# A change to a kernel

A Trainium2 kernel in raw Bass. Each change is traced through the code before it is run; then its result is given, and at the end why.

## The inputs

From the reference program:

~~~python
D_MODEL = 1024
BATCH = 1
SEQ = 1024
DEPTH = 1
DEC_BATCH = 8
DEC_SEQ = 1
PAST_LEN = 4096
PAGE_SIZE = 128
ATTN_WIDTH = D_MODEL // 2
POOL_WIDTH = D_MODEL - ATTN_WIDTH
N_HEADS = 8
HEAD_DIM = ATTN_WIDTH // N_HEADS
POOL_WINDOWS = (2, 4, 8, 16)
N_POOL_GROUPS = len(POOL_WINDOWS)
POOL_GROUP_DIM = POOL_WIDTH // N_POOL_GROUPS
POOL_STATE_LEN = max(POOL_WINDOWS) - 1
D_FF = -(-8 * D_MODEL // 768) * 256
IN_COLS = 3 * ATTN_WIDTH + N_HEADS + POOL_WIDTH
QBLOCK = 128
DEEPNORM_ALPHA = (2.0 * DEPTH) ** 0.25
DEEPNORM_BETA = (8.0 * DEPTH) ** -0.25
LN_EPS = 1e-5
NEG_INF = -1e30
kernel_name = "hymba_fox_poolformer_deepnorm_step"
~~~

The reference program's inputs, by name, type and shape:

~~~text
x_prompt: float32 [1, 1024, 1024]
x_sample: float32 [8, 1, 1024]
cache_k: float32 [1, 320, 128, 8, 64]
cache_v: float32 [1, 320, 128, 8, 64]
cache_logf: float32 [1, 320, 128, 8]
state_pool: float32 [1, 8, 15, 512]
page_table: int32 [8, 32]
w_in: float32 [1, 1024, 2056]
b_f: float32 [1, 8]
w_pool: float32 [1, 4, 128, 128]
pool_scale: float32 [1, 512]
w_o: float32 [1, 1024, 1024]
ln1_g: float32 [1, 1024]
ln1_b: float32 [1, 1024]
w_gate: float32 [1, 1024, 2816]
w_up: float32 [1, 1024, 2816]
w_down: float32 [1, 2816, 1024]
ln2_g: float32 [1, 1024]
ln2_b: float32 [1, 1024]
~~~

## The kernel

This version passes the check below. Parts that the changes do not touch are left out, as marked.

~~~python
from contextlib import ExitStack
import numpy as np
import concourse.bass as bass
from concourse import mybir
F32 = mybir.dt.float32
F32R = mybir.dt.float32r
I32 = mybir.dt.int32
U32 = mybir.dt.uint32
ALU = mybir.AluOpType
ACT = mybir.ActivationFunctionType
AX = mybir.AxisListType
P = 128
D = 1024
KC = D // P
ROWS = 1024
RT = ROWS // P
NB = 8
H = 8
HD = 64
AW = H * HD
PAIRS = H // 2
STEPS = 2 * RT
GROUPS = 4
# ... lines 24 to 42 left out
WS = 3
# ... lines 44 to 49 left out
TILES = list(range(3 * PAIRS)) + [3 * PAIRS + g for g in reversed(range(GROUPS))]
CATORDER = (0, 1, 2, 7, 6, 5, 3, 4)
SLOTS = PAIRS * STEPS
def product_steps():
    share = [RT + 4 - s % RT for s in range(STEPS) for _ in range(2)]
    chunks, last = {}, {}
    for p in range(PAIRS):
        positions = range(3 * p + 3, 3 * p + 6) if p + 1 < PAIRS else range(3 * PAIRS, NWT)
        steps = [(n, m, k) for n in positions for m in range(3) for k in range(KC)]
        at = 0
        for c in range(2 * STEPS):
            to = len(steps) * sum(share[:c + 1]) // sum(share)
            chunks[p, c] = steps[at:to]
            for n, m, k in steps[at:to]:
                last[n] = STEPS * p + c // 2
            at = to
    return chunks, last
CHUNKS, LASTSLOT = product_steps()
ENTRY = {n + WS: x for n, x in LASTSLOT.items() if n + WS < NWT}
# ... lines 69 to 89 left out
OINDEX = {ic: n for n, ic in enumerate(OUTPUT)}
# ... lines 91 to 108 left out
def sample_steps():
# ... lines 110 to 114 left out
    units = {step: TSTART + SPAN_S * n // (len(order) - 1) + 3 * (n >= parts("GU", 0)) for n, step in enumerate(order)}
# ... lines 116 to 125 left out
TINDEX = {step: n for n, step in enumerate(STREAM)}
# ... lines 127 to 142 left out
WTILE = {(kind, f): e for e, (kind, f, _) in enumerate(WORDER)}
class Chain:
    def __init__(self, eng, sem):
        self.eng, self.sem, self.n = eng, sem, 0
# ... lines 147 to 150 left out
def numbered(names):
    return {name: n for n, name in enumerate(names)}
def build(nc, t):
    ctx = ExitStack()
    with ctx:
        def sb(name, shape, dt=F32):
            return ctx.enter_context(nc.sbuf_tensor(name, shape, dt))
        def sem(name):
            return ctx.enter_context(nc.semaphore(name))
        XH = sb("XH", [P, KC, XW], F32R)
        XL = sb("XL", [P, KC, XW], F32R)
        WR = sb("WR", [P, WS, D])
        WH = sb("WH", [P, WS, D], F32R)
        WL = sb("WL", [P, WS, D], F32R)
        R2 = sb("R2", [P, 6, D], F32R)
        ACC = sb("ACC", [P, RT, D])
# ... lines 167 to 170 left out
        blkmask = sb("blkmask_sb", [P, H])
        gumask = sb("gumask_sb", [P, 2 * NB])
        QB = sb("QB", [P, AW])
        SC = sb("SC", [P, NPAGE, H])
        PR = sb("PR", [P, NPAGE, H])
# ... lines 176 to 179 left out
        wfH = sb("wfH", [P, KC, H], F32R)
        wfL = sb("wfL", [P, KC, H], F32R)
        bfc = sb("bfc", [H, 1])
        psc = sb("psc", [P, GROUPS])
        ones = sb("ones", [P, P])
# ... lines 185 to 213 left out
        def tile_slot(n):
            return (n + 2) % WS
        def output_bank(n):
            return PSM[:, n % 4, 0:OCW]
        def output_weights(m):
            if m == 2:
                lo = [WH[:, 2, :], WL[:, 2, :]]
                hi = [R2[:, 4, :], R2[:, 5, :]]
            else:
                part = (WH, WL) if m in (0, 3) else (R2, R2)
                at = 2 * (m in (1, 4))
                hi = [part[0][:, r, :] for r in range(2)]
                lo = [part[1][:, at + r, :] for r in range(2)]
# ... lines 227 to 229 left out
        def raw_weight(e):
            return (e + 2) % WS
        def weight_slot(kind, f):
            if kind == "D":
                return (WH[:, 2, :], WL[:, 2, :]) if f % 2 == 0 else (R2[:, 4, :], R2[:, 5, :])
            n = "GU".index(kind)
            return WH[:, n, :], WL[:, n, :]
# ... lines 237 to 243 left out
        xs_raw, wf_raw = sc[:, 2 * KC * NB:3 * KC * NB], sc[:, 3 * KC * NB:]
# ... lines 245 to 250 left out
        VST = AR[:, 8 * D:9 * D]
        KN = AR[:, 9 * D:10 * D]
        VN = [ACC[:, 5, :], AR[:, 7 * D:8 * D]]
        QX = ACC[:, 6, :]
        KX = [ACC[:, 7, :], ACC[:, 4, :]]
# ... lines 256 to 260 left out
        scanmask = VN[1]
        cum = PR[:].rearrange("p t h -> p (t h)")[:, 0:P]
        SST = sc[:, 0:NWT * NB].rearrange("p (j b) -> p j b", b=NB)
        KE_SLOTS = [ACC[:, 2, :], ACC[:, 3, :], WR[:, 2, :], WR[:, 1, :]]
        EARLY_SCORES = [PR[:], PDN[:].rearrange("p a q n -> p (a q n)").rearrange("p (t h) -> p t h", h=H)]
        WIN_AT = (8 * D + 8, 9 * D + 16)
        SN = AR[0:NB, 2 * D:2 * D + NWT * P]
        UN = WR[0:STATE, 2, AW:D]
        PROD = WR[32:32 + NB, 2, AW:D]
        XR = AR[:, 4 * D:8 * D].rearrange("p (i n) -> p i n", i=HRT)
        WP = QB[:].rearrange("p (g n) -> p g n", g=GROUPS)
        STT = WR[0:NB * STATE, 2, 0:AW]
# ... lines 273 to 280 left out
        def raw_product(n, m):
            kind, p = n % 3, n // 3
            dst = ACC[:, TILES[n] - 3 * PAIRS + GROUPS, :] if n >= 3 * PAIRS else (QX, KX[p % 2], VST)[kind]
            return dst[:, m * TH:min((m + 1) * TH, ROWS)]
# ... lines 285 to 293 left out
        LG2, LB2 = WR[:, 0, :], WR[:, 1, :]
# ... lines 295 to 313 left out
        U = numbered(order + [("w", 0)])
# ... lines 315 to 319 left out
        def raw_slot(e):
            return e % WS if e < KC + 2 * WS else 0
        def raw_count(e):
            return 16 * sum(raw_slot(n) == raw_slot(e) for n in range(e + 1))
        def x_entered(k):
            return 1 if k == 0 else k + 2
        xswf_ld, small_ld, raw_ld = sem("xswf_ld"), sem("small_ld"), [sem(f"raw_ld{n}") for n in range(WS)]
        consts, cons_hi = sem("consts"), sem("cons_hi")
        small_hi, small_lo = sem("small_hi"), sem("small_lo")
        ent_hi, ent_lo = sem("ent_hi"), sem("ent_lo")
        s_full, s_free, pt_full, pt_free, o_full, o_free = (
            sem(n) for n in ("s_full", "s_free", "pt_full", "pt_free", "o_full", "o_free"))
        tb_full, tb_free = sem("tb_full"), sem("tb_free")
        ob_full, ob_free = sem("ob_full"), sem("ob_free")
        dve_chain, pool_chain = sem("dve_chain"), sem("pool_chain")
# ... lines 335 to 341 stand in the diff
        mix_ld, stt_ld, sn_st = sem("mix_ld"), sem("stt_ld"), sem("sn_st")
        sd_done, lnew_done = sem("sd_done"), sem("lnew_done")
        cat_hi, cat_lo = sem("cat_hi"), sem("cat_lo")
        wo_ld, wo_hi, wo_lo = sem("wo_ld"), sem("wo_hi"), sem("wo_lo")
        x_ld, ln1_ld, qb_ld, gb_ld, vs_ld, vs_zero = (sem(n) for n in ("x_ld", "ln1_ld", "qb_ld", "gb_ld", "vs_ld", "vs_zero"))
        n1_var, n1_sd, n1_rs, n1_b, x1_hi, n1_alpha = (sem("n1_" + n) for n in ("var", "sd", "rs", "b", "hi", "alpha"))
        xr_ld = sem("xr_ld")
        ffn_ld = [sem(f"ffn_ld{n}") for n in range(WS)]
        ffn_hi, ffn_lo = sem("ffn_hi"), sem("ffn_lo")
        g_full, u_full, d_full, d_free = sem("g_full"), sem("u_full"), sem("d_full"), sem("d_free")
        silu_done, gu_done, hh_done, hl_done = sem("silu_done"), sem("gu_done"), sem("hh_done"), sem("hl_done")
        k_ld = [sem(f"k_ld{n}") for n in range(KS)]
# ... lines 354 to 364 left out
        e_ld, e_cs, e_gs, e_g1, e_sum, e_var, e_sd, e_rs, e_x1, e_t, e_xt, e_vec_ld = (
            sem("e_" + n) for n in ("ld", "cs", "gs", "g1", "sum", "var", "sd", "rs", "x1", "t", "xt", "vec_ld"))
        e_silu, e_hid, e_y, e_st = (sem("e_" + n) for n in ("silu", "hid", "y", "st"))
        block = ctx.enter_context(nc.Block())
        @block.sync
        def _(sp):
            def pages(n, ring, slot, cache, done, used=None, count=None):
                many = CH if ring is VR else KP
                numbers = [sp.value_load(page[0:1, bass.ds(n * many + j, 1)], min_val=0, max_val=POOL_PAGES - 1)
                           for j in range(many)]
                if used is not None:
                    sp.wait_ge(used, count)
# ... lines 377 to 384 stand in the diff
                    sp.wait_ge(ent_lo, before + 1)
                if e == 1 or e > KC:
                    src = t["w_in"][TILES[0 if e == 1 else e - KC]]
                else:
                    src = t["xT"][:, max(0, e - 1), :]
# ... lines 390 to 398 stand in the diff
            def query_weights(p):
                if p == 0:
                    sp.wait_ge(ent_lo, KC + WS + 1)
                elif p == 1:
                    sp.wait_ge(ent_lo, KC + 2 * WS)
                elif p == 2:
                    sp.wait_ge(qw_used, 1)
                else:
                    sp.wait_ge(ob_full, O["q", 0] + 1)
                sp.dma_start(KE_SLOTS[2 + p % 2], t["w_in"][3 * p]).then_inc(qw_ld[p % 2], 16)
            def early_keys(n):
                if n >= KE:
# ... lines 411 to 420 left out
            for e in range(WS, KC + 2 * WS):
                entry(e)
# ... lines 423 to 426 left out
            entry(KC + 2 * WS)
            query_weights(1)
            sp.wait_ge(cons_hi, 2)
            for dst, src in ((RC, t["rcnt"]), (SEL, t["sel"])):
                sp.dma_start(dst, src).then_inc(mix_ld, 16)
            query_weights(2)
            query_weights(3)
            for x, p, s in slots():
                if x == 6:
                    sp.wait_ge(tb_full, T["g", 1] + 1)
# ... lines 437 to 445 left out
                for n in range(2 * WS + 1, NWT):
                    if ENTRY[n - 1] + 2 == x:
                        entry(KC + n)
# ... lines 449 to 465 left out
            def output_load_raw(m):
                if m >= 1:
                    sp.wait_ge(wo_lo, m)
                sp.dma_start(WR[:, 0:2, :].rearrange("p a n -> p (a n)"), t["w_o4"][OCHUNK[m]]).then_inc(wo_ld, 16)
# ... lines 470 to 474 left out
            def weight_tile(e):
                kind, f, _ = WORDER[e]
                if e >= WS:
                    sp.wait_ge(ffn_lo, e - WS + 1)
                sp.dma_start(WR[:, raw_weight(e), :], weight_source(kind, f)).then_inc(ffn_ld[raw_weight(e)], 16)
            sp.wait_ge(ent_lo, KC + NWT)
# ... lines 481 to 485 left out
            for i in range(HRT):
                if i == 2:
                    sp.wait_ge(tb_full, T["ct", PAIRS - 1] + 1)
# ... lines 489 to 533 left out
            for u in range(LAST):
                b, o = divmod(u, WIN)
                for e in range(WS, len(WORDER)):
                    if WORDER[e - WS][2] + 3 == u:
# ... lines 538 to 588 left out
                else:
                    sp.wait_ge(n2_last, 1)
                sp.dma_start(t["y_p"][i * P:(i + 1) * P, :], ACC[:, i, :]).then_inc(y_st, 16)
            sp.wait_ge(y_st, 16 * RT)
            sp.wait_ge(e_st, 16)
            sp.wait_ge(misc_st, 16 * 4)
            sp.wait_ge(sn_st, 16 * 3)
            sp.wait_ge(kn_st, 16 * PAIRS)
            sp.wait_ge(vn_st, 16 * PAIRS)
        @block.gpsimd
        def _(pool):
            link = Chain(pool, pool_chain)
# ... lines 601 to 608 stand in the diff
                                        ).then_inc(logf_ld, 16)
            pool.dma_start(t["p_s"][:, 0:STATE - 1, :], t["state3"][:, 1:STATE, :]).then_inc(misc_st, 16)
            pool.wait_ge(f_done, 2)
            pool.dma_start(negF_d, fnf[:, 0:ROWS]).then_inc(negF_st, 16)
            pool.wait_ge(ob_free, O["ft"] + 1)
            pool.dma_start(t["f_p"].rearrange("(i p) h -> p i h", p=P), f_rows).then_inc(misc_st, 16)
            pool.dma_start(t["f_s"], f_new[:]).then_inc(misc_st, 16)
            def multiply(n):
                b, c = divmod(n, NKP)
                if n < EARLY:
                    pool.wait_ge(ke_ld[n % KE], 16 * KP * (n // KE + 1))
                    keys = KE_SLOTS[n % KE]
# ... lines 621 to 629 left out
            def entry_rest(n):
                e = KC + n
                pool.wait_ge(ent_hi, e + 1)
                pool.wait_ge(ent_lo, e)
                hi, lo = WH[:, tile_slot(n), :], WL[:, tile_slot(n), :]
                pool.tensor_tensor(lo, WR[:, raw_slot(e), :], hi.bitcast(F32), ALU.subtract).then_inc(ent_lo, 1)
            for x, p, s in slots():
# ... lines 637 to 644 left out
                for n in range(2 * WS, NWT):
# ... lines 646 to 652 left out
            for at in WIN_AT:
                pool.memset(AR[:, at - 8:at], 0.0).then_inc(pads, 1)
            pool.wait_ge(pads, 2)
            for g in reversed(range(GROUPS)):
                n = NWT - 1 - g
                pool.wait_ge(pt_free, 3 * n + 3)
                if g + 1 < GROUPS:
                    pool.wait_ge(s_full, U["w", g + 1] + 1)
                u = ACC[:, GROUPS + g, :]
                pool.tensor_copy(UT[:, g, 0:STATE], u[:, ROWS - STATE:]).then_inc(u_tail, 1)
                at = WIN_AT[0]
                link(pool.tensor_copy(AR[:, at:at + 1], u[:, 0:1]))
                ins = pool.tensor_tensor(AR[:, at + 1:at + ROWS], u[:, 1:], u[:, 0:ROWS - 1], ALU.add)
                for n in range(1, g + 1):
                    link(ins)
                    src, dst = WIN_AT[(n + 1) % 2], WIN_AT[n % 2]
                    ins = pool.tensor_tensor(AR[:, dst:dst + ROWS], AR[:, src:src + ROWS],
                                             AR[:, src - 2 ** n:src + ROWS - 2 ** n], ALU.add)
# ... lines 671 to 675 left out
            for c, dst in ((1, t["k_s"]), (2, t["v_s"])):
                pool.dma_start(dst.rearrange("b (p n) -> b p n", p=PAIRS), qkv[:, c]).then_inc(sn_st, 16)
            pool.dma_start(t["p_s"][:, STATE - 1, :], SN[:, 3 * PAIRS * P:]).then_inc(sn_st, 16)
            def rest(e):
# ... lines 680 to 682 left out
                pool.tensor_tensor(lo, WR[:, raw_weight(e), :], hi.bitcast(F32), ALU.subtract).then_inc(ffn_lo, 1)
# ... lines 684 to 702 left out
        def _(act):
            def entry_hi(e):
                act.wait_ge(raw_ld[raw_slot(e)], raw_count(e))
                if e == 1 or e > KC:
                    n = 0 if e == 1 else e - KC
                    if n >= WS:
                        act.wait_ge(pt_full, 3 * (n - WS) + 3)
                    dst = WH[:, tile_slot(n), :]
                else:
                    dst = XH[:, max(0, e - 1), 0:ROWS]
                act.copy(dst, WR[:, raw_slot(e), :]).then_inc(ent_hi, 1)
            def keep(n, m):
                act.wait_ge(pt_full, 3 * n + m + 1)
                if n == 0:
                    act.wait_ge(small_lo, 2)
                elif 3 <= n < 3 * PAIRS:
# ... lines 719 to 721 left out
                    elif kind == 2:
                        act.wait_ge(tb_full, T["vn", p - 1] + 1)
                    elif p >= 2:
                        act.wait_ge(conv_lo, 6 * (p - 2) + 6)
                        act.wait_ge(tb_full, T["kn", p - 2] + 1)
                elif n >= 3 * PAIRS:
                    g = TILES[n] - 3 * PAIRS
                    if g == 0:
                        act.wait_ge(tb_full, T["kn", PAIRS - 1] + 1)
# ... lines 731 to 739 left out
            def query_hi(p, hh):
                a = slice(64 * hh, 64 * hh + 64)
                act.wait_ge(pt_free, 9 * p + 3)
                if p >= 1:
                    act.wait_ge(s_full, U["s", STEPS * (p - 1) + RT * hh + RT - 1] + 1)
                act.copy(R2[a, 3 * hh, :], QX[a, :]).then_inc(conv_hi, 1)
            def key_hi(p, hh, n):
                a, b = slice(64 * hh, 64 * hh + 64), slice(64 - 64 * hh, 128 - 64 * hh)
                act.wait_ge(pt_free, 9 * p + 6)
                if p >= 1:
                    act.wait_ge(s_full, U["s", STEPS * (p - 1) + RT * hh + RT - 1] + 1)
                act.copy(R2[(a, b)[n], 3 * hh + 1, :], KX[p % 2][a, :]).then_inc(conv_hi, 1)
            def store_rows(kind, p):
                act.wait_ge(tb_free, T[kind, p] + 1)
                src, dst, stored = (KN, t["k_p"], kn_st) if kind == "kn" else (VN[p % 2], t["v_p"], vn_st)
                act.dma_start(dst[:, p * P:(p + 1) * P].rearrange("(i q) n -> q i n", q=P),
                              src.rearrange("q (i n) -> q i n", i=RT)).then_inc(stored, 16)
            def key_rows(p):
                act.wait_ge(tb_full, T["kn", p] + 1)
# ... lines 759 to 762 left out
            def keep_pair(p):
                act.wait_ge(tb_full, T["ct", p] + 1)
# ... lines 765 to 769 left out
            def output_hi(m):
# ... lines 771 to 773 left out
                elif m < 3:
                    act.wait_ge(pt_full, 3 * NWT)
                    act.wait_ge(s_full, U["s", SLOTS - 1] + 1)
                else:
                    act.wait_ge(o_full, OINDEX[(HRT - 1, 0) if m == 3 else (RT - 1, 1)] + 1)
                hi = (WH[:, 0:2, :], R2[:, 0:2, :], R2[:, 4:6, :], WH[:, 0:2, :], R2[:, 0:2, :])[m]
                act.copy(hi, WR[:, 0:2, :]).then_inc(wo_hi, 1)
            def cat_rows_hi(half, k):
                act.wait_ge(pt_full, 3 * NWT)
                if k < PAIRS:
                    act.wait_ge(tb_free, T["ct", k] + 1)
                else:
                    act.wait_ge(s_free, U["w", k - GROUPS] + 1)
                hc = slice(half * HALF, (half + 1) * HALF)
                act.copy(XH[:, k, hc], ACC[:, k, hc]).then_inc(cat_hi, 1)
# ... lines 789 to 797 stand in the diff
                keep(0, m)
            act.wait_ge(f_z, 1)
            act.activation(fb, fa, ACT.Exp, scale=-1.0).then_inc(f_t, 1)
            query_hi(0, 0)
            act.wait_ge(f_u, 1)
            act.activation(fa, fnf, ACT.Ln).then_inc(f_l, 1)
            for m in range(3):
                keep(1, m)
            key_hi(0, 0, 0)
            key_hi(0, 0, 1)
            query_hi(0, 1)
            key_hi(0, 1, 0)
            key_hi(0, 1, 1)
            entry_hi(KC + WS)
# ... lines 812 to 814 left out
            entry_hi(KC + WS + 1)
            entry_hi(KC + WS + 2)
            for x, p, s in slots():
# ... lines 818 to 834 left out
                if 0 <= v < SLOTS and v % 2:
                    w = (v % RT + 1) * P
                    act.wait_ge(tb_full, T["t", v] + 1)
# ... lines 838 to 853 left out
                for n in range(2 * WS, NWT):
                    if ENTRY[n] == x:
                        entry_hi(KC + n)
# ... lines 857 to 867 left out
            def tile_hi(e):
                kind, f, _ = WORDER[e]
                act.wait_ge(ffn_ld[raw_weight(e)], 16 * (e // WS + 1))
# ... lines 871 to 880 left out
                act.copy(weight_slot(kind, f)[0], WR[:, raw_weight(e), :]).then_inc(ffn_hi, 1)
# ... lines 882 to 884 left out
            def rows_hi(v):
                act.wait_ge(tb_full, T["x1", v] + 1)
# ... lines 887 to 983 left out
        def _(pe):
# ... lines 985 to 996 left out
            PARTS = ((0, 0), (0, 1), (1, 0))
            def product_step(n, m, k):
                w, x = (WH, WL), (XH, XL)
                if k == 0:
                    pe.wait_ge(ent_lo, entered(n))
                    if n >= 1:
                        pe.wait_ge(pt_free, 3 * n + m - 2)
                for a, b in PARTS:
                    ins = pe.matmul(third(n, m), w[a][:, tile_slot(n), k * P:(k + 1) * P], x[b][:, k, m * TH:(m + 1) * TH],
                                    start=(k == 0 and (a, b) == PARTS[0]), stop=(k == KC - 1 and (a, b) == PARTS[-1]))
                if k == KC - 1:
                    ins.then_inc(pt_full, 1)
            def product(n):
                for m in range(3):
                    for k in range(KC):
                        product_step(n, m, k)
            def turn(src, n=RT):
                for i in range(n):
                    ins = pe.transpose(TB[:, i * P:(i + 1) * P], src(i), ident[:])
# ... lines 1016 to 1034 stand in the diff
                pe.transpose(ob[:, i * H:(i + 1) * H], fz[:, i * P:(i + 1) * P], ident[0:H, 0:H])
            pe.transpose(ob[0:NB, RT * H:(RT + 1) * H], fz[:, ROWS:FRW], ident[0:H, 0:H]).then_inc(ob_full, 1)
            product(2)
            claim_tb(T["kn", 0])
            pe.wait_ge(pt_free, 6)
            turn(lambda i: KX[0][:, i * P:(i + 1) * P]).then_inc(tb_full, 1)
            pe.wait_ge(cons_hi, 2)
            def scores(x, p, s):
                hh, i = s // RT, s % RT
                if i == 0:
                    pe.wait_ge(conv_hi, 6 * p + 3 * hh + 3)
                    pe.wait_ge(conv_lo, 6 * p + 3 * hh + 3)
                ps, w = claim(U["s", x]), (i + 1) * P
# ... lines 1048 to 1056 left out
                ins.then_inc(s_full, 1)
# ... lines 1058 to 1068 left out
            def turn_pair(p):
                claim_tb(T["ct", p])
                pe.wait_ge(ob_free, O["pv", STEPS * p + STEPS - 1] + 1)
                turn(lambda i: AO[:, i * P:(i + 1) * P]).then_inc(tb_full, 1)
            def mixer(g):
                pe.wait_ge(d_done, GROUPS - g)
                ps, at = claim(U["w", g]), window(g)
                pe.wait_ge(mix_ld, 16 * 3)
                for half in range(2):
                    hc = slice(half * HALF, (half + 1) * HALF)
                    ins = pe.matmul(ps[:, hc], WP[:, g, :], AR[:, at + half * HALF:at + (half + 1) * HALF],
                                    start=True, stop=True)
                ins.then_inc(s_full, 1)
            def sample_queries(m):
                ob = claim_ob(O["q", m])
                for p in (2 * m, 2 * m + 1):
                    pe.wait_ge(qw_ld[p % 2], 16 * (p // 2 + 1))
                    for k in range(KC):
                        ins = pe.matmul(ob[0:NB, (p % 2) * P:(p % 2 + 1) * P], xs_raw[:, k * NB:(k + 1) * NB],
                                        KE_SLOTS[2 + p % 2][:, k * P:(k + 1) * P], start=(k == 0), stop=(k == KC - 1))
                    ins.then_inc(ob_full if p % 2 else qw_used, 1)
            for x, p, s in slots():
# ... lines 1091 to 1094 left out
                if x == 2:
                    pe.wait_ge(suf_scan, 2)
                    ob = claim_ob(O["c"])
                    for m in range(2):
                        ins = pe.matmul(ob[:, m * H:(m + 1) * H], cum, suftot[:, m, :], start=True, stop=True)
                    ins.then_inc(ob_full, 1)
                if x in (4, 5):
                    pe.wait_ge(ob_free, O["c"] + 1)
                    claim_tb(T["g", x - 4])
                    turn(lambda h: LS[:, x - 4, h * P:(h + 1) * P]).then_inc(tb_full, 1)
                if s == 1 and p < PAIRS:
                    claim_tb(T["vn", p])
                    pe.wait_ge(pt_free, 9 * p + 9)
                    turn(lambda i: VST[:, i * P:(i + 1) * P]).then_inc(tb_full, 1)
                if s == 2 and p >= 1:
                    turn_pair(p - 1)
                if s == 11 and p + 1 < PAIRS:
                    claim_tb(T["kn", p + 1])
                    pe.wait_ge(pt_free, 9 * p + 15)
                    turn(lambda i: KX[(p + 1) % 2][:, i * P:(i + 1) * P]).then_inc(tb_full, 1)
# ... lines 1115 to 1118 left out
                if 0 <= v < SLOTS:
                    claim_tb(T["t", v])
                    pe.wait_ge(e_done, v + 1)
                    turn(lambda i: L[v % 2][:, i * P:(i + 1) * P], n=v % RT + 1).then_inc(tb_full, 1)
# ... lines 1123 to 1129 left out
            def turn_sample(m):
# ... lines 1131 to 1134 left out
                ins.then_inc(tb_full, 1)
# ... lines 1136 to 1147 left out
            ins.then_inc(tb_full, 1)
# ... lines 1149 to 1155 left out
            def rows_turn(v):
                claim_tb(T["x1", v])
                pe.wait_ge(n1_b, v + 1)
                turn(lambda k: ACC[:, v, k * P:(k + 1) * P]).then_inc(tb_full, 1)
# ... lines 1160 to 1162 left out
            for n, (i, c) in enumerate(OUTPUT):
# ... lines 1164 to 1170 left out
                for r, k in enumerate(CATORDER):
# ... lines 1172 to 1175 left out
                    for at, (a, b) in enumerate(PARTS):
                        ins = pe.matmul(output_bank(n), (XH, XL)[a][:, k, i * P:(i + 1) * P], wo[b][k // 4][:, k % 4, :],
                                        start=(r == 0 and at == 0), stop=(r == KC - 1 and at == 2))
# ... lines 1179 to 1191 left out
            def first_unit(u):
# ... lines 1193 to 1202 left out
                for k in (2 * (n % 4), 2 * (n % 4) + 1):
                    for at, (a, b) in enumerate(PARTS):
                        ins = pe.matmul(PSM[:, bank, :], (hi, lo)[a][:, k * P:(k + 1) * P],
                                        (XH, XL)[b][:, k, half * HALF:(half + 1) * HALF],
                                        start=(k == 0 and at == 0), stop=(k == KC - 1 and at == 2))
                if half == 1 and n % 4 == 3:
                    ins.then_inc(g_full if kind == "G" else u_full, 1)
            def product_unit(kind, f, k):
# ... lines 1211 to 1221 left out
                for n, (a, b) in enumerate(PARTS):
# ... lines 1223 to 1228 left out
            def down_unit(j, n):
# ... lines 1230 to 1237 left out
                for r in range(PAIR):
                    w = weight_slot("D", 2 * j + r)
                    for m, (a, b) in enumerate(PARTS):
# ... lines 1241 to 1244 left out
            def spread_maximum(b):
                pe.wait_ge(m_dg, b + 1)
                pe.matmul(PSM[:, 7, 0:H], ones[0:H, :], dg[:], start=True, stop=True).then_inc(m_b, 1)
            def denominator(b):
                pe.wait_ge(m_sum, b * 2 + 2)
                pe.matmul(PSM[:, 7, 16:17], PD[:].rearrange("p a n -> p (a n)"), ones[:, 0:1], start=True, stop=False)
                pe.matmul(PSM[:, 7, 16:17], PND[:].rearrange("p a n -> p (a n)"), ones[:, 0:1],
# ... lines 1252 to 1261 left out
            def to_columns(b):
                pe.wait_ge(am_done, b + 1)
                pe.wait_ge(den_inv, b + 1)
                for c in range(AW // P):
                    ins = pe.matmul(PSM[:, 7, 32 + c:33 + c], AM[:, c * P:(c + 1) * P], ones[:, 0:1], start=True, stop=True)
# ... lines 1267 to 1317 left out
            def sample_sum(g):
                pe.wait_ge(e_gs, g + 1)
                for i in range(min(4, FT - 4 * g)):
                    ins = pe.matmul(PSM[:, 7, 2 * NB * i:2 * NB * (i + 1)], gu_s[:, i * P:(i + 1) * P], gumask[:],
                                    start=True, stop=True)
                ins.then_inc(e_sum, 1)
            def sample(u):
                if u in SUMS:
                    sample_sum(SUMS.index(u))
                for step, at in SUNIT.items():
                    if at == u:
# ... lines 1329 to 1352 left out
        def _(dve):
            link = Chain(dve, dve_chain)
            def entry_lo(e):
                dve.wait_ge(ent_hi, e + 1)
                if e == 1 or e > KC:
                    n = 0 if e == 1 else e - KC
                    hi, lo = WH[:, tile_slot(n), :], WL[:, tile_slot(n), :]
                else:
                    hi, lo = (part[:, max(0, e - 1), 0:ROWS] for part in (XH, XL))
                dve.tensor_tensor(lo, WR[:, raw_slot(e), :], hi.bitcast(F32), ALU.subtract).then_inc(ent_lo, 1)
            def query_lo(p, hh):
                a, b = slice(64 * hh, 64 * hh + 64), slice(64 - 64 * hh, 128 - 64 * hh)
                dve.wait_ge(conv_hi, 6 * p + 3 * hh + 1)
                dve.tensor_tensor(R2[b, 3 * hh, :], QX[a, :], R2[a, 3 * hh, :].bitcast(F32), ALU.subtract
                                  ).then_inc(conv_lo, 1)
            def key_lo(p, hh, n):
                a, b = slice(64 * hh, 64 * hh + 64), slice(64 - 64 * hh, 128 - 64 * hh)
                dve.wait_ge(conv_hi, 6 * p + 3 * hh + 2)
                dve.tensor_tensor(R2[(a, b)[n], 3 * hh + 2, :], KX[p % 2][a, :], R2[a, 3 * hh + 1, :].bitcast(F32),
                                  ALU.subtract).then_inc(conv_lo, 1)
# ... lines 1373 to 1387 left out
            def mixer_input(g):
                at = window(g)
                win, u = AR[:, at:at + ROWS], ACC[:, GROUPS + g, :]
                dve.wait_ge(u_win, GROUPS - g)
                dve.wait_ge(mix_ld, 16 * 3)
                link(dve.tensor_tensor(win[:, 0:16], win[:, 0:16], RC[:, g, :], ALU.mult))
                link(dve.tensor_tensor(win[:, 0:16], win[:, 0:16], u[:, 0:16], ALU.subtract))
                dve.scalar_tensor_tensor(out=win[:, 16:], in0=win[:, 16:], scalar=0.5 ** (g + 1), in1=u[:, 16:],
                                         op0=ALU.mult, op1=ALU.subtract).then_inc(d_done, 1)
            def mixer_output(g):
                dve.wait_ge(s_full, U["w", g] + 1)
                dve.wait_ge(u_tail, GROUPS - g)
                dve.tensor_scalar(ACC[:, GROUPS + g, :], S, psc[:, g:g + 1], None, ALU.mult).then_inc(s_free, 1)
            def output_lo(m):
                dve.wait_ge(wo_hi, m + 1)
                hi, lo = output_weights(m)
                for r in range(2):
                    raw = WR[:, r, :].rearrange("p (k n) -> p k n", n=OCW)
                    ins = dve.tensor_tensor(lo[r], raw, hi[r].bitcast(F32), ALU.subtract)
                ins.then_inc(wo_lo, 1)
            def cat_rows_lo(half, r):
                k = CATORDER[r]
                hc = slice(half * HALF, (half + 1) * HALF)
                dve.wait_ge(cat_hi, half * KC + r + 1)
                dve.tensor_tensor(XL[:, k, hc], ACC[:, k, hc], XH[:, k, hc].bitcast(F32), ALU.subtract
                                  ).then_inc(cat_lo, 1)
            def keep_sample(m):
# ... lines 1415 to 1427 stand in the diff
            for m, bank in enumerate((0, 1, 4)):
                ins = dve.tensor_scalar(fz[:, m * TH:(m + 1) * TH], PSM[0:H, bank, 0:TH], bfc[:], None, ALU.add)
                ins.then_inc(tb_free if m == 2 else s_free if m == 1 else dve_chain, 1)
            link.n += 1
            dve.wait_ge(dve_chain, link.n)
            dve.wait_ge(s_free, 1)
            dve.wait_ge(tb_free, 1)
            dve.scalar_tensor_tensor(out=fa, in0=fz, scalar=-1.0, in1=fz, op0=ALU.mult, op1=ALU.max).then_inc(f_z, 1)
            dve.wait_ge(f_t, 1)
            dve.tensor_scalar(fnf, fb, 1.0, None, ALU.add).then_inc(f_u, 1)
            query_lo(0, 0)
            dve.wait_ge(f_l, 1)
            link(dve.tensor_scalar(fnf, fnf, -1.0, None, ALU.add))
            link(dve.tensor_tensor(fnf, fb, fnf, ALU.subtract))
            link(dve.tensor_tensor(fa, fa, fnf, ALU.add))
            link(dve.tensor_single_scalar(fz, fz, 0.0, ALU.min))
            dve.tensor_tensor(fz, fz, fa, ALU.subtract).then_inc(f_done, 1)
            dve.wait_ge(f_done, 1)
            link(dve.tensor_tensor_scan(fnf[:, 0:ROWS], fone, fz[:, 0:ROWS], 0.0, ALU.mult, ALU.subtract))
# ... lines 1447 to 1450 left out
            dve.wait_ge(small_lo, 2)
            link(dve.tensor_copy(f_rows.rearrange("p i h -> p (i h)"), OB[:, 0:RT * H]))
# ... lines 1453 to 1456 left out
            for n in range(WS):
                entry_lo(KC + WS + n)
            for x, p, s in slots():
                if x < SLOTS:
                    hh, i = s // RT, s % RT
                    w = (i + 1) * P
                    dve.wait_ge(s_full, U["s", x] + 1)
                    if i == 0:
                        dve.wait_ge(nf_ld[hh], 16 * (p + 1))
                    if x >= 2:
                        dve.wait_ge(tb_full, T["t", x - 2] + 1)
# ... lines 1468 to 1485 left out
                if x == 2:
                    dve.wait_ge(suf_scan, 2)
                    dve.wait_ge(ob_full, O["c"] + 1)
                    for m in range(2):
                        ls = LS[:, m, :].rearrange("p (h k) -> p h k", h=H)
                        tot = OB[:, m * H:(m + 1) * H].rearrange("p (h o) -> p h o", o=1).to_broadcast([P, H, P])
                        ins = dve.tensor_tensor(ls, tot, ls, ALU.subtract)
                    ins.then_inc(ob_free, 1)
                if x in (4, 5):
                    m = x - 4
                    dve.wait_ge(tb_full, T["g", m] + 1)
                    dve.tensor_copy(GT[:, m, :].rearrange("p (r h) -> p r h", h=H),
                                    TB.rearrange("p (h r) -> p r h", h=H)).then_inc(tb_free, 1)
                if s == 1 and p < PAIRS:
                    dve.wait_ge(tb_full, T["vn", p] + 1)
# ... lines 1501 to 1504 left out
                if 0 <= v < SLOTS:
                    if v % 2 == 0:
                        w = (v % RT + 1) * P
                        dve.wait_ge(tb_full, T["t", v] + 1)
# ... lines 1509 to 1516 left out
                    if ERED[n] == x and EMUL.index(EMUL[n]) != n:
                        reduce_keys(n)
                if x in MIXSLOT:
                    mixer_output(MIXSLOT[x])
                v = x - 2
                if v >= 0:
                    q, r = divmod(v, STEPS)
                    hh, i = r // RT, r % RT
                    dve.wait_ge(ob_full, O["pv", v] + 1)
                    dve.wait_ge(inv_done, v + 1)
                    if r == 0 and q >= 1:
                        dve.wait_ge(tb_full, T["ct", q - 1] + 1)
                    dve.tensor_scalar(AO[:, i * P + hh * HD:i * P + hh * HD + HD], OB[:, 0:HD],
# ... lines 1530 to 1535 stand in the diff
                if x + 1 in MIXSLOT:
                    mixer_input(MIXSLOT[x + 1])
                if x == SLOTS - 2:
                    output_lo(0)
            def output(n):
                i, c = OUTPUT[n]
                dve.wait_ge(o_full, n + 1)
                cols = slice(c * OCW, (c + 1) * OCW)
                dve.scalar_tensor_tensor(out=ACC[:, i, cols], in0=(XR if i < HRT else ACC)[:, i, cols], scalar=ALPHA,
                                         in1=output_bank(n), op0=ALU.mult, op1=ALU.add).then_inc(o_free, 1)
            def statistics(i, rows, src, done):
                for half in range(2):
                    ins = dve.bn_stats(st[0:rows, half, :], src[:, half * HALF:(half + 1) * HALF])
                link(ins)
                link(dve.bn_aggr(mv[0:rows, i, :], st[0:rows, :, :].rearrange("p a n -> p (a n)")))
                dve.tensor_scalar(sd[0:rows, i, 1:2], mv[0:rows, i, 1:2], EPS, None, ALU.add).then_inc(done, 1)
            def inverse(i, rows, done):
                link(dve.reciprocal(rs[0:rows, i, 0:1], sd[0:rows, i, 0:1]))
# ... lines 1554 to 1557 left out
            def row_scale(i):
                link(dve.bn_aggr(mv[:, i, :], st[:].rearrange("p a n -> p (a n)")))
# ... lines 1560 to 1562 left out
                link(dve.scalar_tensor_tensor(out=ACC[:, i, :], in0=ACC[:, i, :], scalar=mv[:, i, 0:1], in1=LG,
                                              op0=ALU.subtract, op1=ALU.mult))
# ... lines 1565 to 1570 left out
            def rows_lo(v):
                cols = slice(v * P, (v + 1) * P)
                dve.wait_ge(x1_hi, v + 1)
                dve.tensor_tensor(XL[:, :, cols], TB.rearrange("p (k n) -> p k n", k=KC),
                                  XH[:, :, cols].bitcast(F32), ALU.subtract).then_inc(tb_free, 1)
            def row_maximum(b):
# ... lines 1577 to 1582 left out
                link(dve.scalar_tensor_tensor(out=score, in0=score, scalar=SCALE, in1=GB[:], op0=ALU.mult, op1=ALU.add))
                link(dve.tensor_reduce(mxp[:], score.rearrange("p t h -> p h t"), AX.X, ALU.max))
                dve.tensor_tensor(mxp[0:NB, :], mxp[0:NB, :], LNEW[:, bass.ds(b, 1), :].rearrange("p o h -> p (o h)"),
                                  ALU.max).then_inc(m_max, 1)
            def head_maximum(b):
                dve.wait_ge(m_t, b + 1)
                link(dve.tensor_reduce(gm[:], PSM[0:H, 6, 0:P], AX.X, ALU.max))
# ... lines 1590 to 1597 left out
            def sample_inputs():
                dve.wait_ge(tb_free, T["sn", 1] + 1)
                qkv = SN[:, 0:3 * PAIRS * P].rearrange("b (p c n) -> b c p n", p=PAIRS, c=3)
                link(dve.tensor_tensor(PROD.rearrange("b (p n) -> b p n", p=PAIRS), qkv[:, 0], qkv[:, 1], ALU.mult))
                link(dve.tensor_reduce(snew[:], PROD.rearrange("b (h n) -> b h n", h=H), AX.X, ALU.add))
                link(dve.scalar_tensor_tensor(out=snew[:], in0=snew[:], scalar=SCALE, in1=f_new[:],
                                              op0=ALU.mult, op1=ALU.subtract))
# ... lines 1605 to 1614 left out
            for g in range(GROUPS):
                ins = dve.scalar_tensor_tensor(out=SD[:, g, :], in0=SS[:, g, :], scalar=0.5 ** (g + 1), in1=us[:, g, :],
                                               op0=ALU.mult, op1=ALU.subtract)
            ins.then_inc(sd_done, 1)
            dve.wait_ge(tb_full, T["un"] + 1)
# ... lines 1620 to 1627 left out
            for n in range(len(OUTPUT)):
# ... lines 1629 to 1645 left out
                if n in ROWEND or i >= HRT and c == 2:
                    dve.wait_ge(o_free, n + 1)
                    if i < HRT:
                        half_statistics(i, 0)
                        link(half_statistics(i, 1))
                    else:
                        link(half_statistics(i, int(c == 2)))
# ... lines 1653 to 1667 left out
            def subtract_maximum(b):
                dve.wait_ge(m_b, b + 1)
                link(dve.tensor_copy(Mb[:], PSM[:, 7, 0:H]))
                dve.tensor_tensor(PR[:], scores_of(b), Mb[:].rearrange("p (o h) -> p o h", o=1).to_broadcast([P, NPAGE, H]),
                                  ALU.subtract).then_inc(m_sub, 1)
                dve.tensor_tensor(lsub[:], LNEW[:, bass.ds(b, 1), :].rearrange("p o h -> p (o h)"), Mb[0:NB, :],
                                  ALU.subtract).then_inc(m_sub, 1)
            def sum_probabilities(b):
                dve.wait_ge(m_exp, b * 2 + 2)
                link(dve.tensor_reduce(psum_row[:], PR[:].rearrange("p t h -> p h t"), AX.X, ALU.add))
                for dst, src, rows in ((PD, psum_row, P), (PND, PN, NB)):
                    dve.tensor_copy(dst[0:rows, :, 0:H], src[0:rows, :].rearrange("p (o h) -> p o h", o=1
# ... lines 1680 to 1683 left out
            def own_heads(b):
                dve.wait_ge(v_used, b * NCH + NCH)
                dve.wait_ge(den_inv, b + 1)
                dve.scalar_tensor_tensor(out=AM.rearrange("p (h n) -> p h n", h=H),
                                         in0=PSM[:, 6, :].rearrange("p (h n) -> p h n", h=H), scalar=rden[:],
                                         in1=blkmask[:].rearrange("p (h o) -> p h o", o=1).to_broadcast([P, H, HD]),
# ... lines 1690 to 1698 left out
            def hidden_lo(f):
                dve.wait_ge(hh_done, f + 1)
                dve.tensor_tensor(R2[:, 2 * (f % 2) + 1, :], GU, R2[:, 2 * (f % 2), :].bitcast(F32), ALU.subtract
# ... lines 1702 to 1757 left out
            def sample_mean(n, done):
                for q in range(4):
# ... lines 1760 to 1764 left out
                    if q == 1:
                        link(ins)
                link(ins)
                statistics(RT, NB, xs2, done)
            def sample_scale(n):
# ... lines 1770 to 1772 left out
                link(dve.tensor_scalar(xs2, xs2, rs[0:NB, RT, 0:1], rs[0:NB, RT, 1:2], ALU.mult, ALU.add))
# ... lines 1774 to 1785 left out
            for u in range(LAST):
# ... lines 1787 to 1801 left out
                if u == (NB - 2) * WIN + ROWMAX + 2:
                    link(dve.memset(CSP, 0.0))
                if u == (NB - 1) * WIN + SUBTRACT + 2:
                    dve.wait_ge(m_sub, 2 * NB)
                    link(dve.memset(hidp, 0.0))
# ... lines 1807 to 1839 left out
def kernel(x_prompt, x_sample, cache_k, cache_v, cache_logf, state_pool, page_table, w_in, b_f, w_pool, pool_scale,
# ... lines 1841 to 1843 left out
    def chunked(a):
        return a.reshape(KC, P, -1).transpose(1, 0, 2)
    def tiles(a, width):
        c = chunked(a)
        return c.reshape(P, KC, -1, width).transpose(2, 0, 1, 3).reshape(-1, P, KC * width)
    arr = {name: np.asarray(a) for name, a in locals().items() if name in (
# ... lines 1850 to 1853 left out
    wf, u = win[:, 3 * AW:3 * AW + H], win[:, 3 * AW + H:]
    pair_order = np.concatenate([m[:, p * P:(p + 1) * P] for p in range(PAIRS) for m in (q, k, v)] + [u], axis=1)
    table = arr["page_table"].reshape(-1)
    def sample_stream():
        out = np.zeros((len(STREAM), P, 2 * D), np.float32)
        for n, (kind, g, r) in enumerate(STREAM):
            if kind in "WD":
# ... lines 1861 to 1863 left out
                out[n] = rows.reshape(2, P, D).transpose(1, 0, 2).reshape(P, -1)
            else:
                width = min(HALF, DFF - g * HALF)
                m = np.stack([chunked(arr[w][0])[:, :, g * HALF:(g + 1) * HALF] for w in ("w_gate", "w_up")], axis=1)
                rounds = HALF // width
                m = m[:, :, 2 * rounds * r:2 * rounds * (r + 1)].reshape(P, 2, rounds, 2, width)
                out[n] = m.transpose(0, 2, 1, 3, 4).reshape(P, -1)
        return out
    row = np.arange(P)
    blkmask = np.zeros((P, H), np.float32)
    for j in range(4):
        for h in range(H):
            blkmask[32 * j + h, h] = 1
    gumask = np.zeros((P, 2 * NB), np.float32)
    for j in range(4):
# ... lines 1879 to 1886 stand in the diff
        w = 2 ** (g + 1)
        rcnt[:, g] = 1.0 / np.minimum(np.arange(16) + 1, w)
        for b in range(NB):
            sel[b, STATE - (w - 1):, g, b] = 1
    newmask = np.where(np.eye(NB, dtype=bool)[:, :, None], 0, NEG) * np.ones((1, 1, H))
    ins = {
        "xT": chunked(x.T), "xsT": chunked(xs.T).reshape(P, -1), "x": x, "xs": xs,
        "w_in": tiles(pair_order, P), "wf": chunked(wf).reshape(P, -1), "bf": arr["b_f"].reshape(H, 1),
        "w_pool": arr["w_pool"][0].transpose(1, 0, 2), "pscale": arr["pool_scale"].reshape(GROUPS, P).T,
        "ws": sample_stream(), "w_o4": tiles(arr["w_o"][0], OCW),
        "ffn": np.stack([tiles(arr["w_gate"][0], P), tiles(arr["w_up"][0], P), arr["w_down"][0].reshape(FT, P, D)], axis=1),
        "cache_k": arr["cache_k"].reshape(POOL_PAGES, P, AW), "cache_v": arr["cache_v"].reshape(POOL_PAGES, P, AW),
        "logf": arr["cache_logf"][0].transpose(0, 2, 1).reshape(POOL_PAGES, H * P),
        "state": arr["state_pool"].reshape(NB * STATE, AW),
        "page": table.reshape(1, -1), "page_row": table.reshape(2, P).T,
# ... lines 1902 to 1908 stand in the diff
            "k_s": (NB, AW), "v_s": (NB, AW), "f_s": (NB, H), "p_s": (NB, STATE, AW)}
    nc = bacc.Bacc("TRN2", target_bir_lowering=False, num_devices=1)
    arrays = {name: np.ascontiguousarray(a) for name, a in ins.items()}
    t = {name: nc.dram_tensor(name, a.shape, mybir.dt.from_np(a.dtype), kind="ExternalInput").ap()
         for name, a in arrays.items()}
    for name, shape in outs.items():
        t[name] = nc.dram_tensor(name, shape, F32, kind="ExternalOutput").ap()
    t["state3"] = t["state"].rearrange("(b s) n -> b s n", s=STATE)
    build(nc, t)
    r = run_bass_kernel_spmd(nc, [arrays], core_ids=[0]).results[0]
    return (r["y_p"].reshape(1, ROWS, D), r["y_s"].reshape(NB, 1, D),
            r["k_p"].reshape(1, 1, ROWS, H, HD), r["v_p"].reshape(1, 1, ROWS, H, HD), r["f_p"].reshape(1, 1, ROWS, H),
            r["p_p"].reshape(1, 1, STATE, AW), r["k_s"].reshape(1, NB, 1, H, HD), r["v_s"].reshape(1, NB, 1, H, HD),
            r["f_s"].reshape(1, NB, 1, H), r["p_s"].reshape(1, NB, STATE, AW))
~~~

## The check

Each version is built for the chip and then run in the instruction-level simulator with its race detector on. The run must end, and the outputs must be finite and agree with the reference within bounds. A version can fail by a data race, a semaphore race, a deadlock, NaN or inf, wrong values, a read of memory that it has not written, or a refusal by the build. The simulator fills memory that was never written with NaN and refuses most reads of bytes that still belong to an earlier tile.

## Change 1, to the kernel above

~~~diff
--- before.py
+++ after.py
@@ -335,7 +335,7 @@
         f_z, f_t, f_u, f_l, f_done = (sem("f_" + n) for n in ("z", "t", "u", "l", "done"))
         negF_st, g_st, misc_st = sem("negF_st"), sem("g_st"), sem("misc_st")
         nf_ld = [sem("nf_ld0"), sem("nf_ld1")]
-        idx_ld, logf_ld = sem("idx_ld"), sem("logf_ld")
+        idx_ld, logf_ld, mask_done = sem("idx_ld"), sem("logf_ld"), sem("mask_done")
         suf_scan, conv_hi, conv_lo = sem("suf_scan"), sem("conv_hi"), sem("conv_lo")
         kn_st, vn_st, e_done, inv_done = sem("kn_st"), sem("vn_st"), sem("e_done"), sem("inv_done")
         pads, u_win, u_tail, d_done = sem("pads"), sem("u_win"), sem("u_tail"), sem("d_done")
@@ -377,8 +377,6 @@
                 for j, p in enumerate(numbers):
                     sp.dma_start(ring[slot][:, j * AW:(j + 1) * AW],
                                  cache[bass.ds(p, 1), :, :].rearrange("a p n -> (a p) n")).then_inc(done[slot], 16)
-            for dst, src in ((xs_raw, t["xsT"]), (wf_raw, t["wf"])):
-                sp.dma_start(dst, src).then_inc(xswf_ld, 16)
             def entry(e):
                 if e >= WS:
                     before = max(n for n in range(e) if raw_slot(n) == raw_slot(e))
@@ -390,9 +388,12 @@
                 sp.dma_start(WR[:, raw_slot(e), :], src).then_inc(raw_ld[raw_slot(e)], 16)
             def row_bias(p, hh):
                 sp.dma_start(NF[hh], negF_d[2 * p + hh:2 * p + hh + 1, :].to_broadcast([P, ROWS])).then_inc(nf_ld[hh], 16)
-            for e in range(WS):
-                entry(e)
-            for dst, src in ((bfc[:], t["bf"]), (scanmask, t["scanmask"]), (cum, t["cum"]),
+            entry(0)
+            for dst, src in ((wf_raw, t["wf"]), (xs_raw, t["xsT"])):
+                sp.dma_start(dst, src).then_inc(xswf_ld, 16)
+            entry(1)
+            entry(2)
+            for dst, src in ((bfc[:], t["bf"]), (cum, t["cum"]),
                              (ident[:], t["ident"]), (causal, t["causal"]), (psc[:], t["pscale"]),
                              (gumask[:], t["gumask"]), (page[:], t["page"]), (LNEW[:], t["newmask"]), (blkmask[:], t["blkmask"])):
                 sp.dma_start(dst, src).then_inc(small_ld, 16)
@@ -601,8 +602,11 @@
             for tile, value in ((ones, 1.0), (PN, 0.0)):
                 pool.memset(tile[:], value).then_inc(consts, 1)
             pool.memset(eps[:], EPS).then_inc(consts, 1)
+            link(pool.memset(scanmask, 1.0))
+            pool.memset(scanmask.rearrange("p (h k) -> p h k", h=H)[:, :, 0:1], 0.0).then_inc(mask_done, 1)
             pool.dma_start(page_row[:], t["page_row"]).then_inc(idx_ld, 16)
             pool.wait_ge(idx_ld, 16)
+            pool.wait_ge(ent_hi, KC)
             for m in range(2):
                 pool.indirect_dma_start(LF[:, m, :], None, t["logf"],
                                         bass.IndirectOffsetOnAxis(ap=page_row[:, m:m + 1].bitcast(U32), axis=0)
@@ -789,9 +793,11 @@
             act.wait_ge(xswf_ld, 32)
             act.copy(XH[:, :, ROWS:], xs_raw.rearrange("p (k n) -> p k n", k=KC)).then_inc(small_hi, 1)
             act.copy(wfH[:].rearrange("p k n -> p (k n)"), wf_raw).then_inc(small_hi, 1)
-            for e in range(KC + WS):
+            entry_hi(0)
+            act.wait_ge(ent_hi, 2)
+            for e in range(2, KC + WS):
                 entry_hi(e)
-            act.wait_ge(small_ld, 16 * 10)
+            act.wait_ge(small_ld, 16 * 9)
             act.copy(identR[:], ident[:]).then_inc(cons_hi, 1)
             act.copy(causalR[:], causal).then_inc(cons_hi, 1)
             for m in range(3):
@@ -1016,19 +1022,25 @@
                 return ins
             w, x = (wfH, wfL), (XH, XL)
             fbank = [PSM[0:H, bank, 0:TH] for bank in (0, 1, 4)]
-            pe.wait_ge(small_lo, 2)
             for k in range(KC):
-                pe.wait_ge(ent_lo, x_entered(k))
-                for m in range(3):
-                    for n, (a, b) in enumerate(PARTS):
+                if k == 0:
+                    pe.wait_ge(small_hi, 2)
+                    pe.wait_ge(small_lo, 1)
+                else:
+                    pe.wait_ge(ent_lo, x_entered(k))
+                for at, (a, b) in enumerate(((0, 0), (1, 0), (0, 1))):
+                    if k == 0 and at == 2:
+                        pe.wait_ge(small_lo, 2)
+                        pe.wait_ge(ent_lo, 1)
+                    for m in range(3):
                         ins = pe.matmul(fbank[m], w[a][:, k, :], x[b][:, k, m * TH:(m + 1) * TH],
-                                        start=(k == 0 and n == 0), stop=(k == KC - 1 and n == 2))
-                    if k == KC - 1 and m >= 1:
-                        ins.then_inc((s_full, tb_full)[m - 1], 1)
+                                        start=(k == 0 and at == 0), stop=(k == KC - 1 and at == 2))
+                        if k == KC - 1 and at == 2 and m >= 1:
+                            ins.then_inc((s_full, tb_full)[m - 1], 1)
                 for m in range(3):
                     product_step(0, m, k)
             product(1)
-            pe.wait_ge(small_ld, 16 * 10)
+            pe.wait_ge(small_ld, 16 * 9)
             pe.wait_ge(f_done, 1)
             ob = claim_ob(O["ft"])
             for i in range(RT):
@@ -1415,13 +1427,16 @@
                 dve.wait_ge(tb_full, T["sn", m] + 1)
                 dve.tensor_copy(SN[:, m * D:(m + 1) * D], TB[0:NB, :]).then_inc(tb_free, 1)
             dve.wait_ge(small_hi, 2)
+            dve.tensor_tensor(wfL[:].rearrange("p k n -> p (k n)"), wf_raw,
+                              wfH[:].rearrange("p k n -> p (k n)").bitcast(F32), ALU.subtract).then_inc(small_lo, 1)
             dve.tensor_tensor(XL[:, :, ROWS:], xs_raw.rearrange("p (k n) -> p k n", k=KC), XH[:, :, ROWS:].bitcast(F32),
                               ALU.subtract).then_inc(small_lo, 1)
-            dve.tensor_tensor(wfL[:].rearrange("p k n -> p (k n)"), wf_raw,
-                              wfH[:].rearrange("p k n -> p (k n)").bitcast(F32), ALU.subtract).then_inc(small_lo, 1)
-            for e in range(KC + WS):
+            entry_lo(0)
+            dve.wait_ge(raw_ld[1], 16)
+            dve.tensor_copy(WH[:, tile_slot(0), :], WR[:, 1, :]).then_inc(ent_hi, 1)
+            for e in range(1, KC + WS):
                 entry_lo(e)
-            dve.wait_ge(small_ld, 16 * 10)
+            dve.wait_ge(small_ld, 16 * 9)
             link(dve.memset(fone, 1.0))
             dve.wait_ge(s_full, U["F"] + 1)
             dve.wait_ge(tb_full, T["F"] + 1)
@@ -1530,6 +1545,7 @@
                                       rinv[:, v % 2:v % 2 + 1], None, ALU.mult).then_inc(ob_free, 1)
                 if x < 2:
                     dve.wait_ge(logf_ld, 32)
+                    dve.wait_ge(mask_done, 1)
                     link(dve.tensor_tensor_scan(LS[:, x, :], scanmask, LF[:, x, :], 0.0, ALU.mult, ALU.add))
                     dve.tensor_copy(suftot[:, x, :], LS[:, x, :].rearrange("p (h k) -> p h k", h=H)[:, :, P - 1]
                                     ).then_inc(suf_scan, 1)
@@ -1879,8 +1895,6 @@
         for b in range(NB):
             gumask[32 * j + b, NB * (j // 2) + b] = 1
     cum = ((row[:, None] // NPAGE == row[None, :] // NPAGE) & (row[:, None] >= row[None, :])).astype(np.float32)
-    scanmask = np.ones((P, H, P), np.float32)
-    scanmask[:, :, 0] = 0
     rcnt = np.zeros((P, GROUPS, 16), np.float32)
     sel = np.zeros((NB, STATE, GROUPS, NB), np.float32)
     for g in range(GROUPS):
@@ -1902,7 +1916,7 @@
         "ln1_g": arr["ln1_g"], "ln1_b": arr["ln1_b"], "ln2_g": arr["ln2_g"], "ln2_b": arr["ln2_b"],
         "ident": np.eye(P, dtype=np.float32),
         "causal": np.where(row[None, :] <= row[:, None], 0, NEG).astype(np.float32),
-        "blkmask": blkmask, "gumask": gumask, "cum": cum, "scanmask": scanmask.reshape(P, -1), "rcnt": rcnt,
+        "blkmask": blkmask, "gumask": gumask, "cum": cum, "rcnt": rcnt,
         "sel": sel.reshape(NB * STATE, GROUPS, NB), "newmask": newmask.astype(np.float32),
     }
     outs = {"y_p": (ROWS, D), "y_s": (NB, D), "k_p": (ROWS, AW), "v_p": (ROWS, AW), "f_p": (ROWS, H), "p_p": (STATE, AW),
~~~

### Trace

1. Hunks in diff order.
 - Semaphores: `mask_done` is added.
 - SP: the `xs_raw`/`wf_raw` loads move behind `entry(0)` and swap order (`xswf_ld`). `entry(1)` and `entry(2)` follow, and `scanmask` leaves the `small_ld` list.
 - Pool: two memsets build `scanmask`; a wait `ent_hi >= KC` precedes the indirect loads of `LF`.
 - ACT: `entry_hi(0)`, then wait `ent_hi >= 2`, then e = 2..10. The `small_ld` count becomes 9*16.
 - PE: the forget-gate product on banks 0, 1, 4 has new waits at k = 0, part order (0,0),(1,0),(0,1), and m as the inner loop. The `small_ld` count is 9*16.
 - DVE: `wfL` comes before the `XL` sample columns (`small_lo`). DVE makes the hi part of entry 1 (`ent_hi`), and `small_ld` is 9*16.
 - DVE scan: wait `mask_done >= 1`.
 - Host: the `scanmask` array and input are removed.

2. `small_ld` count. The list is now bfc, cum, ident, causal, psc, gumask, page, LNEW, blkmask: nine loads, 144. The ACT, PE and DVE waits all say 16 * 9. Any SP wait on `small_ld` before `value_load` of `page` is in lines left out, so it is not judged.

3. `xswf_ld`. `entry(0)` has e < WS, so it issues with no wait. The two loads still total 32, and ACT waits for 32 before reading either, so completion order between them does not matter. DVE reads both raw buffers after `small_hi >= 2`, which follows that wait.

4. `ent_hi` now has two incrementing engines. Can a wait be met by the wrong increment?
 - ACT's `entry_hi(0)` gives 1. ACT then stops at `act.wait_ge(ent_hi, 2)`.
 - DVE's `entry_lo(0)` waits for `ent_hi >= 1`, which only ACT can supply at that point. DVE then waits `raw_ld[1] >= 16` and copies into `WH[:, tile_slot(0), :]`, slot (0+2)%3 = 2, giving 2.
 - ACT resumes with e = 2, giving 3. DVE's `entry_lo(1)` waits for 2, its own copy.
 - For e = 10, ACT gives 11 and `entry_lo(10)` waits for 11. Counts and order agree, with no cycle.

5. Raw slot reuse. Entry 4 takes slot 1 again and SP first waits `ent_lo >= 2`, which is `entry_lo(1)`. That follows the DVE copy and reads the same `WR[:, 1, :]`, so neither reader is overwritten and `raw_ld[1]` cannot reach 32 before the DVE wait for 16. The DVE copy is fp32 in SBUF to float32r in SBUF, with both starts on all 128 partitions. VectorE can read and write SBUF.

6. Pool wait. `ent_hi >= 8` needs entries 0..7. Their loads need `ent_lo` only, and those conversions come from ACT and DVE with no printed Pool input. Pool's first three `consts` memsets (`ones`, `PN`, `eps`) precede it. The `LF` loads are consumed at x < 2, after these entries, so no cycle appears.

7. `scanmask` is `AR[:, 7D:8D]`, 1024 floats viewed as 8 x 128.
 - The first memset sets 1.0. It is linked on `pool_chain` before the second memset sets column 0 of each head to 0.0. The values equal those of the removed host array.
 - DVE waits `mask_done >= 1` at x = 0 and 1, directly ahead of the scan. The next printed use as `VN[1]` is for pair 1, from x = 17, after both scans.
 - The Trainium skill's GPSIMD page warns that consecutive Pool instructions are not a barrier between Q7 cores. Here each core rewrites its own partitions, and a link stands between them too.

8. `small_lo` order. Value 1 now means `wfL` is written; value 2 adds the sample columns of `XL`. ACT's `keep(0, m)` waits for 2, which is unaffected. For PE, part (1,0) uses `wfL` x `XH` and needs value 1. Part (0,1) uses `wfH` x `XL` and needs value 2 plus `ent_lo >= 1`. Both are waited before at == 2.

9. PE accumulation at k = 0. Each bank gets start at at == 0 and stop at k = 7, at == 2. Banks 0, 1 and 4 are distinct, so each start clears only its own bank, and interleaving m does not mix groups. At k = 7, at = 2, m = 1 increments `s_full` and m = 2 increments `tb_full`. Matmuls complete in program order, so m = 0 is finished by then.

10. PE hi operand at k = 0, at = 0. The matmul reads `w[0]` = `wfH[:, 0, :]` and `x[0]` = `XH[:, 0, m*TH:(m+1)*TH]`. The m = 0 range is in the prompt columns `0:ROWS`. Who writes it, and does PE wait for that write?
 - The writer is ACT's `entry_hi(0)`: `dst = XH[:, max(0, e - 1), 0:ROWS]`, signalled by `ent_hi` = 1.
 - PE's waits are `pe.wait_ge(small_hi, 2)` and `pe.wait_ge(small_lo, 1)`.
 - `small_hi` = 2 comes from the `XH[:, :, ROWS:]` and `wfH` copies, both ahead of `entry_hi(0)` in ACT's program.
 - `small_lo` = 1 comes from DVE's `wfL` subtraction, which waits only for `small_hi >= 2`.
 - Neither implies `ent_hi >= 1`. The first wait that does is `pe.wait_ge(ent_lo, 1)`, because `entry_lo(0)` waits for `ent_hi >= 1`. It stands at at == 2, after six matmuls have read `XH` chunk 0.

11. Could something earlier on PE close this? The removed `pe.wait_ge(ent_lo, x_entered(0))` was the printed cover for chunk 0 before the first part. PE lines 985 to 996 are left out. The passing version shows no need for a wait on this chunk there, and none is visible. On the printed lines the read is unordered.

12. Timing. ACT begins the 1024-column copy right after the 64-element `wfH` copy, since `raw_ld[0]` was issued first. DVE's `wfL` subtraction is also only 64 elements per partition, and it releases PE. By the Trainium skill's ScalarE page an ACTIVATE costs about 0.83 ns per element, so ACT's copy takes roughly 1 µs. PE can therefore start while that write is in flight.

13. For k = 1..7, `ent_lo >= k + 2` covers both parts: k = 1 needs entry 2 and waits for 3; k = 7 needs entry 8 and waits for 9. `product_step(0, m, k)` keeps its own `ent_lo` wait through `entered(0)`, whose definition is left out.

14. Weighing. The counts, the shared `ent_hi` and the mask all close. The open place is `XH[:, 0, :]`, written by ACT and read by PE at k = 0 in parts (0,0) and (1,0), with nothing ordering the two. Unwritten bytes (NaN) may also be what PE reads, but the unordered access is the underlying fault and the race detector should meet it at those first matmuls. The forecast is a data race on SBUF.

Verdict before the run: it fails with a data race (chance of passing: 5 in 100).

### Result

The version read memory that it had not written, or went out of bounds.

~~~text
RuntimeError: Attempt to read data for sbuf tensor XH (id: 6) accessed memory that's uninitialized
~~~

## Trying a fix

Step 10 found this fault: the uninitialized read of `XH` (id: 6) is the matmul at k = 0, at = 0, before `entry_hi(0)` supplies `ent_hi` = 1. PE must wait for that count; waiting for `ent_lo` there would undo the early start on the hi part.

~~~diff
--- before.py
+++ after.py
@@ -1026,4 +1026,5 @@
                 if k == 0:
                     pe.wait_ge(small_hi, 2)
+                    pe.wait_ge(ent_hi, 1)
                     pe.wait_ge(small_lo, 1)
                 else:
~~~

The first increment of `ent_hi` can only be ACT's, since DVE adds the second after `entry_lo(0)` has waited for the first. The new wait therefore covers `XH[:, 0, 0:ROWS]`, and the uncounted second increment is ordered after the counted one. ACT needs nothing from PE there, so no cycle arises. Remaining risks are a `small_ld` count or an overlap of `scanmask` in a left-out line; they look modest. Chance of passing: 88 in 100.

The patched version passed the check.

The pass confirms that with `pe.wait_ge(ent_hi, 1)` the kernel runs to correct outputs with no race reported; it was not run on a chip. The patch cures the fault: it puts ACT's write of chunk 0 before PE's first read. It gives up no part of the change, as parts (0,0) and (1,0) may still run ahead of `ent_lo` = 1. The left-out lines and memory layout caused no failure in this run.

## Why change 1 failed

The deciding rule is in the Trainium skill's architecture overview: engines run in parallel and synchronize only through semaphores, so a wait orders only what its increment follows. Before the change, `pe.wait_ge(ent_lo, x_entered(k))` with `x_entered(0)` = 1 protected this read, because `entry_lo(0)` itself waits for the hi part. A chip would be harmed too: PE could multiply stale SBUF bytes, giving wrong `f` outputs; not run.

The trace in hindsight. The place was found in steps 10 to 12; the class was chosen wrongly in step 14: "the unordered access is the underlying fault and the race detector should meet it at those first matmuls". That assumed, without checking, that the race report comes before the memory check. The printed code pointed the other way. `small_lo` = 1 needs one 64-element subtraction after `small_hi` = 2, while `entry_hi(0)` must first wait for `raw_ld[0]`. `XH[:, 0, 0:ROWS]` has no earlier printed writer, and the check fills unwritten memory with NaN and lists a read of it as a failure of its own.

Step 12's reason "since `raw_ld[0]` was issued first" does not hold: issue order does not order the completion of DMAs, so ACT may still be waiting for `raw_ld[0]` when PE reads, with no write in flight.

Steps 3, 4 and 11 hold, and step 10 places `small_hi` = 2 ahead of `entry_hi(0)` correctly. Step 4's order of increments is also what makes the count of 1 in the patched version safe: DVE's uncounted second increment is ordered after the first.

To carry over. When a wait on a lo part is delayed so that hi-part products can start sooner, check that a wait on the hi part's own semaphore replaces what it implied. If the unordered read is also the buffer's first use and the reader can arrive before the writer, weigh an uninitialised read ahead of a race report.
